# A change to a kernel

A Trainium2 kernel in Tile. Each change is traced through the code before it is run; then its result is given, and at the end why.

## The inputs

From the reference program:

~~~python
D_MODEL = 1024
BATCH = 1
SEQ = 256
DEPTH = 2
DEC_BATCH = 1
DEC_SEQ = 1024
PAST_LEN = 256
GRID_W = 64
N_EVEN = (DEPTH + 1) // 2
N_ODD = DEPTH // 2
EPS = 1e-6
ROPE_BASE = 10000.0
NEG_INF = -1e30
Q_BLOCK = 128
A_HEADS = 16
A_KV_HEADS = 4
A_HEAD_DIM = 64
A_WIDTH = A_HEADS * A_HEAD_DIM
A_KV_WIDTH = A_KV_HEADS * A_HEAD_DIM
WINDOW = 128
BLOCK = 128
B_HEADS = 4
B_HEAD_DIM = 256
B_WIDTH = B_HEADS * B_HEAD_DIM
B_CHUNK = 64
B_CONV = 3
C_HEADS = 16
C_NOPE = 64
C_ROPE = 32
C_VDIM = 64
C_Q_RANK = 384
C_KV_RANK = 256
C_WIDTH = C_HEADS * C_VDIM
AB_SIZES = [A_WIDTH, A_KV_WIDTH, A_KV_WIDTH, A_WIDTH, B_WIDTH, B_WIDTH, B_WIDTH, B_WIDTH, B_WIDTH, 4 * B_HEADS]
AB_IN = sum(AB_SIZES)
AB_SPLITS = [sum(AB_SIZES[:i + 1]) for i in range(len(AB_SIZES) - 1)]
C_SIZES = [C_Q_RANK, C_KV_RANK, C_ROPE, C_WIDTH]
C_IN = sum(C_SIZES)
C_SPLITS = [sum(C_SIZES[:i + 1]) for i in range(len(C_SIZES) - 1)]
kernel_name = "hybrid_dit_swa_mlstm_mla_step"
F32 = jnp.float32
~~~

The reference program's inputs, by name, type and shape:

~~~text
x_prompt: float32 [1, 256, 1024]
x_sample: float32 [1, 1024, 1024]
cache_a_k: float32 [1, 1, 256, 4, 64]
cache_a_v: float32 [1, 1, 256, 4, 64]
state_b_mem: float32 [1, 1, 2, 4, 256, 256]
state_b_norm: float32 [1, 1, 2, 4, 256]
state_b_max: float32 [1, 1, 2, 4]
cache_c_kv: float32 [1, 1, 256, 256]
cache_c_krope: float32 [1, 1, 256, 32]
c: float32 [1, 1024]
c_ctx: float32 [1024]
norm_g: float32 [2, 1024]
w_mod: float32 [2, 1024, 3072]
b_mod: float32 [2, 3072]
w_in_ab: float32 [1, 1024, 7696]
sink_a: float32 [1, 16]
conv_b: float32 [1, 3, 2048]
gate_bias_b: float32 [1, 16]
norm_b: float32 [1, 1024]
w_out_ab: float32 [1, 2048, 1024]
w_in_c: float32 [1, 1024, 1696]
q_norm_c: float32 [1, 384]
w_qb_c: float32 [1, 384, 1536]
kv_norm_c: float32 [1, 256]
w_kvb_c: float32 [1, 256, 2048]
w_out_c: float32 [1, 1024, 1024]
final_norm: float32 [1024]
~~~

## The kernel

This version passes the check below. Parts that the changes do not touch are left out, as marked.

~~~python
# ... lines 1 to 4 stand in the diff
import concourse.bass as bass
import concourse.tile as tile
from concourse import mybir
F32 = mybir.dt.float32
F32R = mybir.dt.float32r
BF16 = mybir.dt.bfloat16
AF = mybir.ActivationFunctionType
ALU = mybir.AluOpType
AX = mybir.AxisListType
PSUM = bass.MemoryType.PSUM
DRAM = bass.MemoryType.DRAM
D = 1024
TS = 1024
TP = 256
T = TS + TP
PAST = 256
NT = T // 128
KD = D // 128
EPS = 1e-6
# ... lines 24 to 65 left out
class Kern:
    def __init__(self, tc, I, O, dbg):
        self.tc, self.nc, self.I, self.O, self.dbg = tc, tc.nc, I, O, dbg
        self.uid = 0
    def nm(self, s):
        self.uid += 1
        return f"{s}_{self.uid}"
    def mm(self, out, lhsT, rhs, start, stop):
        return self.nc.tensor.matmul(out, lhsT, rhs, start=start, stop=stop)
    def tr(self, out, in_):
        p = in_.shape[0]
        self.nc.tensor.transpose(out, in_, self.ident[:p, :p])
    def t(self, pool, shape, dt, tag, bufs=None):
        return pool.tile(shape, dt, tag=tag, name=self.nm(tag), **({"bufs": bufs} if bufs else {}))
    def set_psum(self, **banks):
        for p in getattr(self, "psum", {}).values():
            p.release()
        self.psum = {k: self.tc.alloc_tile_pool(name=self.nm("ps" + k), bufs=n, space=PSUM, reuse_waits="tile")
                     for k, n in banks.items()}
        for p in reversed(list(self.psum)):
            self.psum[p] = self.psum.pop(p)
    def bank(self, k):
        return self.t(self.psum[k], [128, 512], F32, k)
    def ps(self):
        return self.bank("mm" if "mm" in self.psum else "S")
    def psS(self):
        return self.bank("S")
    def psT(self):
        return self.bank("T")
    def psV(self):
        return self.bank("V")
    def dma(self, out, in_):
        f = lambda a: a.bitcast(F32) if a.dtype == F32R else a
        self.nc.sync.dma_start(f(out), f(in_))
    def dma_act(self, out, in_):
        self.nc.scalar.dma_start(out, in_)
def body(tc, I, O, dbg=None, stop_at=None):
    K = Kern(tc, I, O, dbg)
    with ExitStack() as ctx:
        K.const = ctx.enter_context(tc.tile_pool(name="const", bufs=1))
        K.dram = ctx.enter_context(tc.tile_pool(name="dram", bufs=1, space=DRAM))
        K.left = lambda n: tc.alloc_tile_pool(name=n, bufs=1, side="left", reuse_waits="tile")
        K.right = lambda n: tc.alloc_tile_pool(name=n, bufs=1, side="right", reuse_waits="tile")
        K.set_psum(S=6, T=2)
        setup_consts(K)
# ... lines 111 to 123 stand in the diff
    nc, c = K.nc, K.const
    small = c.tile([128, 6, 128], F32, tag="small", name="small")
    K.dma(small, K.I["k_small"].rearrange("p (a f) -> p a f", a=6))
    K.small = small
    K.ident = small[:, 0, :]
    K.mbf = c.tile([128, 3, 128], BF16, tag="mbf", name="mbf")
    nc.vector.tensor_copy(K.mbf[:, 0, :], small[:, 0, :])
    nc.vector.tensor_copy(K.mbf[:, 1:3, :], small[:, 4:6, :])
    K.vpad = c.tile([128, 2, 2], F32, tag="vpad", name="vpad")
    nc.vector.memset(K.vpad, 0.0)
    nc.vector.memset(K.vpad[:, 0, 0:1], 1.0)
    K.mhalf = c.tile([128, 1], F32, tag="mhalf", name="mhalf")
    nc.vector.memset(K.mhalf, -0.5)
def setup_cond(K, sp):
    nc, c = K.nc, K.const
    K.condT = c.tile([128, 16], F32, tag="condT", name="condT")
    crow = sp.tile([16, 128], F32, tag="crow", name="crow")
    cth = sp.tile([16, 128], F32, tag="cth", name="cth")
# ... lines 142 to 144 left out
    nc.vector.scalar_tensor_tensor(crow, cth, 1.0, crow, ALU.add, ALU.mult)
    ps = K.ps()
    K.tr(ps[:, 0:16], crow)
    nc.vector.tensor_copy(K.condT, ps[:, 0:16])
    K.cond4 = c.tile([128, KD, 4], F32R, tag="cond4", name="cond4")
    cv = K.condT.rearrange("p (c k) -> p k c", c=2)
    nc.vector.tensor_copy(K.cond4[:, :, 0:2], cv)
    nc.vector.tensor_sub(K.cond4[:, :, 2:4], cv, K.cond4[:, :, 0:2].bitcast(F32))
    grow = sp.tile([16, 128], F32, tag="grow", name="grow")
    K.dma(grow, K.I["norm_g"].rearrange("l (k p) -> (l k) p", p=128))
    K.gcol = c.tile([128, 16], F32, tag="gcol", name="gcol")
# ... lines 156 to 181 stand in the diff
    B = c.tile([128, 2, 8], F32, tag=f"B{l}", name=f"B{l}")
    for cd in range(2):
        nc.vector.tensor_copy(B[:, cd, :], mv[:, cd, 0, :])
        nc.vector.scalar_tensor_tensor(A[:, cd, :], mv[:, cd, 1, :], 1.0, K.gcol[:, l * 8:(l + 1) * 8],
                                       ALU.add, ALU.mult)
    K.A[l], K.Bm[l] = A, B
class ModBlock:
    def __init__(self, K, l, f0):
        self.K, self.l, self.f = K, l, slice(f0, f0 + 128)
    def load(self, depth):
        K = self.K
        self.w = load_w(K, K.mp, K.I["w_mod"][self.l], [(self.f.start, 128)], 2 * depth, 128, "m", 4, depth)
        self.bm = K.t(K.mp, [4, 128], F32, "bmod", depth)
        K.nc.vector.memset(self.bm, 0.0)
        K.dma(self.bm[0:2], K.I["b_mod"][self.l:self.l + 1, self.f].to_broadcast([2, 128]))
    def run(self):
        K, bm, w = self.K, self.bm, self.w
        ps = K.ps()
        for k in range(KD):
            for i in range(2):
                K.mm(ps[0:4, 0:128], K.cond4[:, k, :], w[k][i], k + i == 0, k + i == KD)
        K.nc.vector.scalar_tensor_tensor(bm, ps[0:4, 0:128], 0.5, bm, ALU.mult, ALU.add)
        K.dma(K.modd[self.l][:, self.f], bm)
class DenseBlock:
    def __init__(self, K, wp, cols, fn, *size, src="w_in_ab"):
        self.K, self.wp, self.cols, self.fn, self.size, self.src, self.w = K, wp, cols, fn, size, src, None
    def load(self):
        if self.w is None:
# ... lines 210 to 215 stand in the diff
    def ask(self, depth):
        while self.mods and len(self.asked) < depth:
# ... lines 218 to 224 stand in the diff
            if step:
                self.ask(depth)
            if self.blocks:
                self.blocks[0].load()
            for cost in b.run():
                self.t += cost
                if step and self.asked and self.t >= step:
# ... lines 232 to 237 stand in the diff
            self.ask(depth)
def mod_cols(K, l, sp):
    nc = K.nc
    rows = K.t(sp, [64, 128], F32, "modrow", 1)
    for a in range(4):
        K.dma(rows[a * 16:(a + 1) * 16, :], K.modd[l][a, 0:2 * D].rearrange("(k p) -> k p", p=128))
    ps = K.psT()
    K.tr(ps[:, 0:64], rows)
    mc = K.t(sp, [128, 64], F32, "modc", 1)
    nc.vector.tensor_copy(mc, ps[:, 0:64])
    nc.vector.tensor_add(mc[:, 0:32], mc[:, 0:32], mc[:, 32:64])
    mod_ab(K, l, mc[:, 0:32].rearrange("p (c a k) -> p c a k", c=2, a=2))
def gate_sum(K, l, sp):
    g = K.t(sp, [16, 2, 128], F32, "gsum", 1)
    for cd in range(2):
        for i in range(2):
            K.dma(g[cd * 8:cd * 8 + 8, i, :], K.modd[l][2 * i + cd, 2 * D:3 * D].rearrange("(k p) -> k p", p=128))
    K.nc.vector.tensor_add(g[:, 0, :], g[:, 0, :], g[:, 1, :])
    K.dma(K.gs[l], g[:, 0, :])
def gate_rows(K, p, l):
    return [gate_row(K, p, l, cd, f"gate{cd}") for cd in range(2)]
def gate_row(K, p, l, cd, tag="gate"):
    t = K.t(p, [128, D], F32, tag, 1)
    K.dma(t, K.gs[l][cd * 8:cd * 8 + 8, :].rearrange("k p -> (k p)").unsqueeze(0).to_broadcast([128, D]))
    return t
def rstd_of(K, pool, ss, n, eps, tag):
    nc = K.nc
    w = ss.shape[1]
    r = K.t(pool, [128, w], F32, tag, 4)
    nc.vector.tensor_scalar(r, ss, 1.0 / n, eps, ALU.mult, ALU.add)
    nc.gpsimd.tensor_tensor(r, r, K.mhalf.to_broadcast([128, w]), ALU.pow)
    return r
def hT_chunk(K, l, ci, xs_tiles, tmp_pool):
    nc = K.nc
    tok0, N = CHUNKS[ci]
    cd = 0 if ci < 2 else 1
    A, B = K.A[l], K.Bm[l]
    for k in range(KD):
        ps = K.psT()
        for i, xs in enumerate(xs_tiles):
            K.tr(ps[:, i * 128:(i + 1) * 128], xs[:, k * 128:(k + 1) * 128])
        t = K.t(tmp_pool, [128, 512], F32, "hT_t", 2)
        nc.vector.tensor_scalar(t[:, 0:N], ps[:, 0:N], A[:, cd, k:k + 1], B[:, cd, k:k + 1], ALU.mult, ALU.add)
        hh = K.hTh[ci][:, k, :]
        hl = K.hTl[ci][:, k, :]
        nc.scalar.copy(hh, t[:, 0:N])
        (nc.gpsimd if k % 3 == 2 else nc.vector).tensor_sub(hl, t[:, 0:N], hh.bitcast(F32))
def xT_chunk(K, ci, xs_tiles, pool):
    N = CHUNKS[ci][1]
    out = []
    for k in range(KD):
# ... lines 289 to 310 stand in the diff
    ss = K.t(pool, [128, 1], F32, "xss", 4)
    nc.scalar.activation(xs, x, AF.Square, accum_out=ss)
    r = rstd_of(K, pool, ss, D, EPS, "xr")
    nc.vector.tensor_scalar(xs, x, r[:, 0:1], None, ALU.mult)
    return xs
def x_src(K, tt):
    if tt < 8:
        return K.I["x_sample"][0, tt * 128:(tt + 1) * 128, :]
    return K.I["x_prompt"][0, (tt - 8) * 128:(tt - 7) * 128, :]
def chunk_of(tt):
    return (tt // 4, tt % 4) if tt < 8 else (2, tt - 8)
def load_w(K, wp, src, cols, bufs=8, width=256, tag="w", kt=2, fbufs=2):
    nc = K.nc
    F = sum(n for _, n in cols)
    out = []
    for a in range(0, KD, kt):
# ... lines 327 to 333 left out
        nc.scalar.copy(wh, wf)
# ... lines 335 to 337 left out
def proj_T(K, w, fs, ci, M=128):
    N = CHUNKS[ci][1]
    ps = K.ps()
    out = ps[0:M, 0:N]
    for k in range(KD):
        wh, wl = w[k]
        h, l = K.hTh[ci][:, k, :], K.hTl[ci][:, k, :]
        a, b = wh[:, fs:fs + M], wl[:, fs:fs + M]
        K.mm(out, a, h, k == 0, False)
        K.mm(out, a, l, False, False)
        K.mm(out, b, h, False, k == KD - 1)
    return ps
def proj_N(K, w, fs, F, tt):
    ci, i = chunk_of(tt)
    s = slice(i * 128, (i + 1) * 128)
    ps = K.ps()
    out = ps[:, 0:F]
    for k in range(KD):
        wh, wl = w[k]
        h, l = K.hTh[ci][:, k, s], K.hTl[ci][:, k, s]
        a, b = wh[:, fs:fs + F], wl[:, fs:fs + F]
        K.mm(out, h, a, k == 0, False)
        K.mm(out, h, b, False, False)
        K.mm(out, l, a, False, k == KD - 1)
# ... lines 362 to 364 left out
def rope(K, pool, ps, P, tok0, N, tab, rot, eng=None):
# ... lines 366 to 373 left out
def split_out(K, pool, src, P, N, scale, dh, dl, eng=None):
    nc = K.nc
    src = src[0:P, 0:N]
    h = K.t(pool, [128, 512], F32R, "so_h", 2)[0:P, 0:N]
    l = K.t(pool, [128, 512], F32R, "so_l", 2)[0:P, 0:N]
    if scale is None:
        nc.scalar.copy(h, src)
        (eng or nc.vector).tensor_sub(l, src, h.bitcast(F32))
    else:
        nc.scalar.mul(h, src, scale)
        nc.vector.scalar_tensor_tensor(l, src, scale, h.bitcast(F32), ALU.mult, ALU.subtract)
    K.dma(dh, h)
    K.dma(dl, l)
def vsplit_out(K, pool, src, ng, dst):
# ... lines 388 to 390 left out
    nc.scalar.copy(t[:, :, 0, :], s)
    nc.vector.tensor_sub(t[:, :, 1, :], s, t[:, :, 0, :].bitcast(F32))
    K.dma(dst, t)
def silu2_out(K, pool, ps, N, dst, tag="sz_th"):
# ... lines 395 to 397 left out
    nc.vector.scalar_tensor_tensor(th, th, 1.0, ps[:, 0:N], ALU.add, ALU.mult)
    K.dma(dst, th if len(dst.shape) == 2 else th.rearrange("p (c t) -> p c t", t=128))
def layer_ab(K):
    nc, I = K.nc, K.I
# ... lines 402 to 405 left out
    d["kh"], d["kl"] = [[dram([128, 1536], F32R, f"k{s}{j}") for j in range(2)] for s in "hl"]
    d["qh"], d["ql"] = [[dram([256, T], F32R, f"q{s}{g}") for g in range(4)] for s in "hl"]
    d["sza"] = [dram([256, T], F32, f"sza{g}") for g in range(4)]
    d["aT"] = [dram([KD, 128, 128], F32, f"aT{t}") for t in range(NT)]
    d["bT"] = [dram([KD, 128, 128], F32, f"bT{t}") for t in range(NT)]
    d["in"] = [dram([NT, 128, 1028], F32, f"in{h}") for h in range(4)]
    d["st"] = [dram([NT, 128, 1024], F32, f"st{h}") for h in range(4)]
    d["sd"] = [dram([NT, 128, 256], F32R, f"sd{h}") for h in range(4)]
    d["g"] = dram([4, NT, 2, 3, 128], F32, "grow")
    K.hTh, K.hTl = [], []
    hp = right("hT0")
    for ci, (t0, N) in enumerate(CHUNKS):
        K.hTh.append(hp.tile([128, KD, N], F32R, tag=f"hh{ci}", name=f"hTh{ci}"))
        K.hTl.append(hp.tile([128, KD, N], F32R, tag=f"hl{ci}", name=f"hTl{ci}"))
    wp = K.wp = right("w0")
    sp = left("start")
    setup_cond(K, sp)
# ... lines 423 to 443 stand in the diff
    for h in range(4):
        blocks += b_proj(K, wp, tp, h)
    mp = K.mp = left("mod")
    K.tp = gtp = left("gtmp")
    dense.run(1, 5.2, 2)
    gates(K, gp, gtp, gt)
    dense.run(5, 5.2, 2)
    dense.finish(2)
    gtp.release()
    mp.release()
# ... lines 454 to 469 stand in the diff
    K.dma(rtab, I["k_ropea"].rearrange("p (a t) -> p a t", a=2))
# ... lines 471 to 488 stand in the diff
    p = right("wo1")
# ... lines 490 to 510 stand in the diff
        K.hTh.append(hp.tile([128, KD, N], F32R, tag=f"hh{ci}", name=f"h1Th{ci}"))
        K.hTl.append(hp.tile([128, KD, N], F32R, tag=f"hl{ci}", name=f"h1Tl{ci}"))
    wp = K.w1 = right("w1")
    sp = right("cst")
    K.cblocks = c_blocks(K)
# ... lines 516 to 522 stand in the diff
        if i == CHUNKS[ci][1] // 128 - 1:
            hT_chunk(K, 1, ci, xst, sp)
            xst = []
    sp.release()
    p.release()
def load_wout(K, p, src, ks):
    nc = K.nc
    stage = [K.t(p, [128, D], F32, "o_y", 2) for _ in range(2)]
    out = [[p.tile([128, D], F32R, tag=f"{t}{i}", name=K.nm(t)) for t in ("woh", "wol")] for i in range(len(ks))]
    for i, (k, (wh, wl)) in enumerate(zip(ks, out)):
        wf = stage.pop(0) if stage else K.t(p, [128, D], F32, "o_y", 2)
        K.dma(wf, src[k * 128:(k + 1) * 128, :])
# ... lines 535 to 543 stand in the diff
    for src in srcs:
        n = sum(src[i + 2] - src[i + 1] for i in range(0, len(src), 3))
        a = K.t(p, [128, nk, 128], F32, "o_a", 2)[:, 0:n, :]
        o = 0
        for i in range(0, len(src), 3):
            m = src[i + 2] - src[i + 1]
            K.dma(a[:, o:o + m, :], src[i][src[i + 1]:src[i + 2]].rearrange("k p t -> p k t"))
            o += m
        ah = K.t(p, [128, nk, 128], F32R, "o_ah", 2)[:, 0:n, :]
        al = K.t(p, [128, nk, 128], F32R, "o_al", 2)[:, 0:n, :]
        nc.scalar.copy(ah, a)
        nc.vector.tensor_sub(al, a, ah.bitcast(F32))
        parts += [(ah[:, k, :], al[:, k, :]) for k in range(n)]
    last = len(parts) - 1
    for n in range(2):
        sl = slice(n * 512, (n + 1) * 512)
        ps = K.ps()
        for i, ((ah, al), (wh, wl)) in enumerate(zip(parts, wt)):
            K.mm(ps, ah, wh[:, sl], i == 0, False)
# ... lines 563 to 569 stand in the diff
    for tt in range(NT):
        ps = proj_N(K, wt, 0, 272, tt)
        blk = tt if tt < 8 else tt + 2
        vsplit_out(K, tp, ps[:, 0:256], 4, d["vhl"][blk])
        nc.vector.tensor_copy(gt[:, tt, :], ps[:, 256:272])
        if tt >= 8:
            v = K.t(tp, [128, 512], F32, "rp_s", 2)[:, 0:256]
            nc.vector.tensor_copy(v, ps[:, 0:256])
            K.dma(K.O["new_cache_a_v"][0, 0, (tt - 8) * 128:(tt - 7) * 128].rearrange("t g d -> t (g d)"), v)
        yield 3
# ... lines 580 to 583 left out
def a_keys(K, wt):
    nc, I, d, tp, rtab = K.nc, K.I, K.d, K.tp, K.rtab
    for j in range(2):
        for ci, (t0, N) in enumerate(CHUNKS):
            ps = proj_T(K, wt, j * 128, ci)
# ... lines 589 to 591 left out
            else:
# ... lines 593 to 595 left out
                pt = K.psT()
                for a in range(2):
                    K.tr(pt[:, a * 128:(a + 1) * 128], kr[:, a * 128:(a + 1) * 128])
                ko = K.t(tp, [128, 512], F32, "rp_s", 2)[:, 0:256].rearrange("p (a f) -> p a f", a=2)
                nc.vector.tensor_copy(ko, pt[:, 0:256].rearrange("p (a f) -> p a f", a=2))
                K.dma(
                    K.O["new_cache_a_k"][0, 0, :, 2 * j:2 * j + 2, :].rearrange("(a p) g d -> p a (g d)", p=128), ko)
            yield 5
        ck = K.t(tp, [128, 512], F32, "rp_s", 2)[:, 0:256].rearrange("p (a f) -> p a f", a=2)
        K.dma(ck, I["cache_a_k"][0, 0, :, 2 * j:2 * j + 2, :].rearrange("(a p) g d -> p a (g d)", p=128))
        pt = K.psT()
        for a in range(2):
            K.tr(pt[:, a * 128:(a + 1) * 128], ck[:, a, :])
        split_out(K, tp, pt[:, 0:256], 128, 256, 0.125, d["kh"][j][:, 1024:1280], d["kl"][j][:, 1024:1280])
def a_sinks(K, ap):
    nc = K.nc
    K.sink = ap.tile([128, 16], F32, tag="sink", name="sink")
    K.dma(K.sink, K.I["sink_a"].to_broadcast([128, 16]))
def a_proj(K, wp, g):
    d = K.d
    def q(wt):
        for ci, (t0, N) in enumerate(CHUNKS):
            for j in range(2):
                ps = proj_T(K, wt, j * 128, ci)
# ... lines 620 to 622 left out
                yield 5
    def z(wt):
        for ci, (t0, N) in enumerate(CHUNKS):
            for j in range(2):
                ps = proj_T(K, wt, j * 128, ci)
                silu2_out(K, K.tp, ps, N, d["sza"][g][j * 128:(j + 1) * 128, t0:t0 + N], "rp_s")
                yield 5
    return [DenseBlock(K, wp, [(o + g * 256, 256)], f, 6, 272) for o, f in ((O_QA, q), (O_ZA, z))]
def a_attn(K, ap, g):
# ... lines 632 to 634 left out
    for nm in ("kh", "kl"):
# ... lines 636 to 638 left out
        kk.append(t)
# ... lines 640 to 642 left out
    for b in range(NT):
        ts_ = slice(b * 128, (b + 1) * 128)
        qs = K.t(ap, [128, 4, 128], F32R, "att_q", 2)
        for half, nm in enumerate(("qh", "ql")):
# ... lines 647 to 660 left out
        for pr in range(2):
            P = K.t(ap, [128, 2, 648], F32, "att_p", 6)
            PP.append(P)
            nm = K.t(ap, [128, 2], F32, "att_nm", 4)
            den = K.t(ap, [128, 2], F32, "att_den", 4)
            for hi in range(2):
# ... lines 667 to 680 left out
                nc.scalar.activation(P[:, hi, off - 128:641], S[:, off:769], AF.Exp, bias=nm[:, hi:hi + 1],
                                     accum_out=den[:, hi:hi + 1])
# ... lines 683 to 692 left out
        for hh in range(4):
# ... lines 694 to 708 left out
def gates(K, pp, gp, gt):
    nc, I = K.nc, K.I
# ... lines 711 to 717 left out
    s = gp.tile([128, NT, 2, 4], F32, tag="gs", name="gs")
# ... lines 719 to 744 left out
    for src, dst in ((GI, LI), (GF, LF)):
# ... lines 746 to 756 left out
    B = gp.tile([36, T], F32, tag="gB", name="gB")
# ... lines 758 to 764 left out
        for rows, rev in ((f, False), (b, True)):
# ... lines 766 to 769 left out
    O = K.O["new_state_b_max"]
# ... lines 771 to 807 left out
    for dr in range(2):
# ... lines 809 to 812 left out
    K.w0 = pp.tile([128, 2, 4, NT], F32, tag="w0b", name="w0b")
# ... lines 814 to 816 left out
    K.cols = []
    for nm, src in (("cv", v), ("cws", ws), ("cem", M)):
        col = pp.tile([128, NT, 36], F32, tag=nm, name=nm)
        ps = K.psT()
# ... lines 821 to 826 left out
    K.cw = pp.tile([128, 3, 16], F32, tag="cw", name="cw")
    ps = K.psT()
# ... lines 829 to 834 left out
    K.nb = pp.tile([128, 8], F32, tag="nb", name="nb")
    ps = K.psT()
# ... lines 837 to 863 left out
        for tt in range(NT):
# ... lines 865 to 872 left out
        for tt in range(NT):
# ... lines 874 to 879 left out
        for ci, (t0, N) in enumerate(CHUNKS):
# ... lines 881 to 887 left out
def mlstm(K, bp, h):
    nc, I, d = K.nc, K.I, K.d
    cv, cws, cem = K.cols
    st, kept = {}, {}
    def new_state(dr, sample):
        C = K.t(bp, [128, 2, 258], F32, "C", 4)
# ... lines 894 to 913 left out
    def step(c, dr, sample, first, last, other, turn=False):
# ... lines 915 to 922 left out
        K.dma(g[:, i:], d["g"][h, c, dr, i:].unsqueeze(0).to_broadcast([128, 3 - i, 128]))
        kT, qT = [X[:, o:o + 256].bitcast(F32).rearrange("p (j t) -> p j t", j=2) for o in (0, 256)]
        vh, vl = X[:, 512:770], X[:, 770:1028]
        if other:
            sf = K.t(bp, [128, 512], F32, "st", 3)
            sd = K.t(bp, [128, 2, 2, 128], F32R, "sd", 2)
            prep(c, dr, kT, qT, g[:, 0:2, :], sf[:, 0:256], sd)
            sh, sl = sd[:, 1, 0, :], sd[:, 1, 1, :]
# ... lines 931 to 934 left out
        else:
            sz = K.t(bp, [128, 512], F32, "stz", 2)
            if not turn:
                sf = K.t(bp, [128, 512], F32, "st", 3)
                K.dma(sf, d["st"][h][c][:, 0:512])
                sd = K.t(bp, [128, 2, 128], F32R, "sdr", 2)
                K.dma(sd, d["sd"][h][c].rearrange("p (a f) -> p a f", a=2))
            K.dma(sz, d["st"][h][c][:, 512:1024])
            sh, sl = sd[:, 0, :], sd[:, 1, :]
        col = 32 * dr + h
        H = K.psS()
        out = H[:, 0:258]
        K.mm(out, sh, vh, True, False)
        K.mm(out, sh, vl, False, False)
        zero = first and not sample
        K.mm(out, sl, vh, False, zero)
        key = (dr, sample)
        if first:
            st[key] = new_state(dr, sample)
        C = st[key]
        if not zero:
            qw = K.t(bp, [128, 2, 128], F32, "qw", 2)
            nc.gpsimd.tensor_mul(qw, qT, g[:, 2, :].unsqueeze(1).to_broadcast([128, 2, 128]))
            qh = K.t(bp, [128, 2, 128], F32R, "qh", 2)
            ql = K.t(bp, [128, 2, 128], F32R, "ql", 2)
            nc.scalar.copy(qh, qw)
# ... lines 961 to 963 left out
            nc.scalar.copy(Ch, C)
            nc.vector.tensor_sub(Cl, C, Ch.bitcast(F32))
            for j in range(2):
                K.mm(out, qh[:, j, :], Ch[:, j, :], False, False)
                K.mm(out, qh[:, j, :], Cl[:, j, :], False, False)
                K.mm(out, ql[:, j, :], Ch[:, j, :], False, j == 1)
        if not (sample and last):
# ... lines 971 to 973 left out
            nc.scalar.mul(kh, km, ws)
            nc.vector.scalar_tensor_tensor(kl, km, ws, kh.bitcast(F32), ALU.mult, ALU.subtract)
            dC = [K.psS() for _ in range(2)]
            for j in range(2):
                o = dC[j][:, 0:258]
                K.mm(o, kh[:, j * 128:(j + 1) * 128], vh, True, False)
                K.mm(o, kh[:, j * 128:(j + 1) * 128], vl, False, False)
                K.mm(o, kl[:, j * 128:(j + 1) * 128], vh, False, True)
            for j in range(2):
                if zero:
                    nc.vector.tensor_copy(C[:, j, :], dC[j][:, 0:258])
                else:
                    nc.vector.scalar_tensor_tensor(C[:, j, :], C[:, j, :], K.w0[:, dr, h, c:c + 1], dC[j][:, 0:258],
                                                   ALU.mult, ALU.add)
        r = K.t(bp, [128, 1], F32, "hr", 4)
        nc.vector.tensor_scalar(r, out[:, 256:257], -1.0, cem[:, c, col:col + 1], ALU.mult, ALU.max)
        nc.vector.tensor_max(r, out[:, 256:257], r)
        nc.vector.reciprocal(r, r)
        if other:
            nc.scalar.activation(sf[:, 256:512], out[:, 0:256], AF.Copy, scale=r[:, 0:1])
            if not turn:
                K.dma(d["st"][h][c][:, 0:512], sf)
            return
        tho, sz = sz[:, 0:256], sz[:, 256:512].rearrange("p (j t) -> p j t", j=2)
        hh = K.t(bp, [128, 256], F32, "hh", 2)
        nc.vector.scalar_tensor_tensor(hh, out[:, 0:256], r[:, 0:1], sf[:, 256:512], ALU.mult, ALU.add)
        nc.vector.scalar_tensor_tensor(hh, tho, 1.0, hh, ALU.add, ALU.mult)
        ss = K.t(bp, [128, 1], F32, "hss", 4)
        nc.scalar.activation(tho, hh, AF.Square, accum_out=ss)
        rs = rstd_of(K, bp, ss, 256, 4 * EPS, "hrs")
        nc.scalar.mul(hh, hh, rs[:, 0:1])
        pt = K.psT()
        for j in range(2):
            K.tr(pt[:, j * 128:(j + 1) * 128], hh[:, j * 128:(j + 1) * 128])
        for j in range(2):
            nc.vector.scalar_tensor_tensor(sz[:, j, :], pt[:, j * 128:(j + 1) * 128],
                                           K.nb[:, 2 * h + j:2 * h + j + 1], sz[:, j, :], ALU.mult, ALU.mult)
        K.dma(d["bT"][c][2 * h:2 * h + 2].rearrange("j p t -> p j t"), sz)
# ... lines 1012 to 1028 stand in the diff
            K.dma(K.O["new_state_b_norm"][0, 0, dr, h].rearrange("(j p e) -> p j e", p=128, e=1),
                              C[:, :, 256:257])
    return first, second
class Mlstm:
    def __init__(self, K, bp, h):
        self.first, self.second = mlstm(K, bp, h)
QSC = float((64 + 32) ** -0.5)
def c_blocks(K):
    d = K.dc = {}
    dram = lambda shape, dt, n: K.t(K.dram, shape, dt, n)
    d["qr"] = [[dram([128, T], F32R, f"cqr{s}{j}") for j in range(4)] for s in range(2)]
    d["kr"] = [dram([32, 1536], F32R, f"ckr{s}") for s in range(2)]
    d["sz"] = [dram([128, T], F32, f"csz{j}") for j in range(8)]
    d["aT"] = [dram([KD, 128, 256], F32, f"caT{c}") for c in range(5)]
    def z_block(z, wt):
        for ci, (t0, N) in enumerate(CHUNKS):
            for j in range(2):
                ps = proj_T(K, wt, j * 128, ci)
                silu2_out(K, K.w1, ps, N, d["sz"][2 * z + j][:, t0:t0 + N])
                yield 5
    def u_block(b, wt):
        for ci, (t0, N) in enumerate(CHUNKS):
            for i in range(N // 128):
                tt = t0 // 128 + i
                ps = proj_N(K, wt, 0, 336, tt)
                K.nc.scalar.copy(K.u[tt][:, b * 336:b * 336 + 336], ps[:, 0:336])
                if b:
                    u_norm(K, tt)
                yield 4
# ... lines 1058 to 1060 left out
    z = [block(672 + 256 * i, 256, partial(z_block, i)) for i in range(4)]
    u = [block(336 * i, 336, partial(u_block, i)) for i in range(2)]
    return [z[0]] + u + z[1:]
def u_norm(K, tt):
    nc, u, p = K.nc, K.u[tt], K.cu
    ss = K.t(p, [128, 2], F32, "uss", 3)
    jk = K.t(p, [128, 384], F32, "ujk", 1)
    nc.scalar.activation(jk, u[:, 0:384], AF.Square, accum_out=ss[:, 0:1])
    nc.scalar.activation(jk[:, 0:256], u[:, 384:640], AF.Square, accum_out=ss[:, 1:2])
    r = K.t(p, [128, 2], F32, "ur", 3)
    nc.vector.tensor_scalar(r[:, 0:1], ss[:, 0:1], 1.0 / 384, EPS, ALU.mult, ALU.add)
    nc.vector.tensor_scalar(r[:, 1:2], ss[:, 1:2], 1.0 / 256, EPS, ALU.mult, ALU.add)
    nc.gpsimd.tensor_tensor(r, r, K.mhalf.to_broadcast([128, 2]), ALU.pow)
    nc.vector.tensor_scalar(u[:, 0:384], u[:, 0:384], r[:, 0:1], None, ALU.mult)
    nc.vector.tensor_scalar(u[:, 384:640], u[:, 384:640], r[:, 1:2], None, ALU.mult)
    if tt >= 8:
        rows = slice((tt - 8) * 128, (tt - 7) * 128)
        K.dma(K.O["new_cache_c_krope"][0, 0, rows, :], u[:, 640:672])
        cko = K.t(p, [128, 256], F32, "cko", 1)
        nc.vector.tensor_mul(cko, u[:, 384:640], K.kvb)
        K.dma(K.O["new_cache_c_kv"][0, 0, rows, :], cko)
def k_rope(K, ci):
    t0, N = CHUNKS[ci] if ci < 3 else (0, 256)
    pt = K.psT()
    for i in range(N // 128):
        K.tr(pt[0:32, i * 128:(i + 1) * 128], K.cc[:, i, 256:288] if ci == 3 else K.u[t0 // 128 + i][:, 640:672])
    src = rope(K, K.cu, pt, 32, t0, N, K.rtab, ROT8) if ci < 2 else pt
    o = (0, 512, 1280, 1024)[ci]
    split_out(K, K.cu, src[0:32, 0:N], 32, N, None, *[K.dc["kr"][s][:, o:o + N] for s in range(2)])
def split_sb(K, src, h, l, scale=None):
    nc = K.nc
    if scale is None:
        nc.scalar.copy(h, src)
        nc.vector.tensor_sub(l, src, h.bitcast(F32))
    else:
        nc.scalar.mul(h, src, scale)
        nc.vector.scalar_tensor_tensor(l, src, scale, h.bitcast(F32), ALU.mult, ALU.subtract)
def layer_c(K):
    nc, I, d = K.nc, K.I, K.dc
# ... lines 1100 to 1104 left out
    K.kvb = cu.tile([128, 256], F32, tag="kvb", name="kvb")
    K.dma(K.kvb, I["kv_norm_c"].to_broadcast([128, 256]))
    K.rtab = cu.tile([128, 2, TS], F32, tag="rtabc", name="rtabc")
    K.cc = cu.tile([128, 2, 288], F32, tag="cc", name="cc")
    K.u = [cu.tile([128, 672], F32, tag=f"u{t}", name=f"u{t}") for t in range(NT)]
    dense = Dense(K.cblocks, [])
    dense.run(1)
# ... lines 1112 to 1115 left out
    ps = K.psT()
    K.tr(ps[:, 0:5], qnr)
    nc.vector.tensor_scalar(ncol[:, 0:3], ps[:, 0:3], QSC, None, ALU.mult)
    nc.vector.tensor_copy(ncol[:, 3:5], ps[:, 3:5])
    dense.run(2)
# ... lines 1121 to 1123 left out
    dense.run(3)
# ... lines 1125 to 1127 left out
    cq = [[lp.tile([128, 3, N], F32R, tag=f"cq{s}{c}", name=f"cq{s}{c}") for c, (_, N) in enumerate(CHUNKS)]
# ... lines 1129 to 1132 left out
    C = Mla(K, wp, cq, ckv)
    C.add_set(sets[0])
    C.weights_v(0)
    C.weights(0)
    sp = left("cqr")
    wr = [sp.tile([128, 3, 512], F32R, tag=f"wr{s}", name=f"wr{s}") for s in range(2)]
    for k in range(3):
        v = [t[:, k, :].rearrange("p (h c) -> p h c", h=16) for t in wr]
        nc.scalar.copy(v[0], wq[:, k, :, 64:96])
        nc.gpsimd.tensor_sub(v[1], wq[:, k, :, 64:96], v[0].bitcast(F32))
    for ci, (t0, N) in enumerate(CHUNKS):
        for k in (0, 1, 2, 3, 4):
            pt = K.psT()
            for i in range(N // 128):
                K.tr(pt[:, i * 128:(i + 1) * 128], K.u[t0 // 128 + i][:, k * 128:(k + 1) * 128])
            if k < 3:
                dst = [t[ci][:, k, :] for t in cq]
            else:
                o = 256 if ci == 2 else 0
                dst = [t[ci][:, k - 3, o:o + N] for t in ckv]
            split_sb(K, pt[:, 0:N], *dst, scale=ncol[:, k:k + 1])
        if ci == 2:
            for k in range(2):
                pt = K.psT()
                for i in range(2):
                    K.tr(pt[:, i * 128:(i + 1) * 128], K.cc[:, i, k * 128:(k + 1) * 128])
                split_sb(K, pt[:, 0:256], *[t[2][:, k, 0:256] for t in ckv])
        for q in range(4):
            ps = K.ps()
            C.products(ps[:, 0:N], [t[:, :, q * 128:(q + 1) * 128] for t in wr], [t[ci] for t in cq], 3)
# ... lines 1163 to 1165 left out
    sp.release()
    cu.release()
    ap = C.ap = left("catt")
    C.add_queries(ap)
    C.add_values(ap, sets[1])
    for c in range(3):
        C.keys(0, c)
    C.queries(0, 0)
    for c in range(3):
        for i in range(2):
            C.values(0, c, i)
    C.add_set(ap)
    K.set_psum(S=3, T=3, V=1, mm=1)
    for p in range(7):
        C.pair(p, C.fill(p))
    fin = {}
    def start_fin():
        for pool in (sets[1], sets[0], wp, lp):
            pool.release()
        p = fin["p"] = right("fin")
        fin["w"] = load_wout(K, p, I["w_out_c"][0], range(KD))
        fin["fn"] = p.tile([128, D], F32, tag="fn", name="fn")
        K.dma(fin["fn"], I["final_norm"].unsqueeze(0).to_broadcast([128, D]))
    def out(tt):
        p = fin["p"]
# ... lines 1191 to 1206 stand in the diff
    K.ps = K.psS
    for tt in range(4, NT):
        out(tt)
    fin["p"].release()
    ap.release()
class Mla:
    SLOTS = ((3, 4, 5), (0, 1, 2), (3, 5, 0), (4, 6, 1), (0, 2, 4), (3, 5, 1), (4, 6, 3), (0, 2, 1))
    def __init__(self, K, wp, cq, ckv):
        self.K, self.wp, self.cq, self.ckv = K, wp, cq, ckv
        self.w, self.KV, self.Q, self.queue = {}, [], [], []
        self.wv = {}
        self.use, self.ahead, self.tail = self.uses(), 0, None
    def add_set(self, pool):
        K, kr, n = self.K, self.K.dc["kr"], len(self.KV)
# ... lines 1221 to 1226 left out
        self.KV.append(keys)
    def add_values(self, *pools):
# ... lines 1229 to 1233 left out
        self.V = {(p, c): tiles[i] for p, row in enumerate(self.SLOTS) for c, i in enumerate(row)}
    def add_queries(self, pool):
        K = self.K
        for c, (_, N) in enumerate(CHUNKS):
            t = [[pool.tile([128, N], F32R, tag=f"cQ{c}{par}{s}", name=f"cQ{c}{par}{s}") for s in range(2)]
                 for par in range(2)]
            for s in range(2):
                K.nc.scalar.mul(t[1][s][0:32, :], K.small.rearrange("p a f -> p (a f)")[0:32, 0:N], 0.0)
            self.Q.append(t)
    def weights(self, p):
        K, wp, nc = self.K, self.wp, self.K.nc
# ... lines 1245 to 1248 left out
        q = [K.t(wp, [128, 3, 2, 64], F32R, f"wq{s}", 1) for s in "hl"]
        nc.scalar.copy(q[0], wq[:, :, :, 0:64])
        nc.gpsimd.tensor_sub(q[1], wq[:, :, :, 0:64], q[0].bitcast(F32))
        kk = [K.t(wp, [128, 2, 2, 64], F32R, f"wk{s}", 1) for s in "hl"]
        nc.scalar.copy(kk[0], wk[:, :, :, 0])
        nc.gpsimd.tensor_sub(kk[1], wk[:, :, :, 0], kk[0].bitcast(F32))
        self.w[p] = [[t.rearrange("p k h c -> p k (h c)") for t in w] for w in (q, kk)]
    def weights_v(self, q):
        K, wp, nc = self.K, self.wp, self.K.nc
        vv = [K.t(wp, [128, 2, 4, 64], F32R, f"wv{s}", 1) for s in "hl"]
        for i in range(2):
# ... lines 1260 to 1263 left out
            nc.scalar.copy(h, wk[:, :, :, 1])
            nc.gpsimd.tensor_sub(l, wk[:, :, :, 1], h.bitcast(F32))
        self.wv[q] = [t.rearrange("p k h c -> p k (h c)") for t in vv]
    def products(self, out, st, mv, kt):
        for k in range(kt):
            for i, (a, b) in enumerate(((0, 0), (0, 1), (1, 0))):
                self.K.mm(out, st[a][:, k, :], mv[b][:, k, :], k + i == 0, k == kt - 1 and i == 2)
    def spread(self, ps, dst, cols):
        for par in range(2):
            r = slice(par * 64, par * 64 + 64)
            split_sb(self.K, ps[r], *[t[r, cols] for t in dst[par]])
    def keys(self, p, c):
        ps = self.K.ps()
        self.products(ps, self.w[p][1], [t[c] for t in self.ckv], 2)
        self.spread(ps, self.KV[p % 2], slice(c * 512, (c + 1) * 512))
    def values(self, q, c, i):
        K = self.K
        ps = K.ps()
        for j in range(2):
            s = slice((2 * i + j) * 128, (2 * i + j + 1) * 128)
            self.products(ps[:, j * 256:(j + 1) * 256], [t[c][:, :, s] for t in self.ckv], self.wv[q], 2)
        src = ps.rearrange("p (j g h d) -> p j g h d", j=2, g=2, h=2)
# ... lines 1286 to 1288 left out
    def queries(self, p, ci):
        K, (t0, N) = self.K, CHUNKS[ci]
        ps = K.ps()
        self.products(ps[:, 0:N], self.w[p][0], [t[ci] for t in self.cq], 3)
        self.spread(ps[:, 0:N], self.Q[ci], slice(0, N))
# ... lines 1294 to 1297 left out
    def fill(self, p):
        q = (p + 1) // 2
        f = [(0, partial(self.queries, p, 1)), (2, partial(self.queries, p, 2)), (4, partial(self.weights, p + 1))]
# ... lines 1301 to 1309 left out
        for _ in self.scores(p):
# ... lines 1311 to 1325 left out
    def scores(self, p):
        K, nc, ap, keys = self.K, self.K.nc, self.ap, self.KV[p % 2]
        for t0, par in ((t0, par) for t0 in range(0, T, 256) for par in range(2)):
            sample = t0 < TS
            ci = t0 // 512
            rows = slice(0, 128 if par else 96)
# ... lines 1332 to 1343 left out
            def finish(b):
                st = K.t(ap, [128, 8], F32, "cst", 4)
                nm, wt, dw, rd = st[:, 0:1], st[:, 1:4], st[:, 4:7], st[:, 7:8]
# ... lines 1347 to 1368 left out
            def one(b, c):
# ... lines 1370 to 1373 left out
                nc.scalar.activation(P[b, c], S, AF.Exp, bias=mx[:, b, c:c + 1],
                                     accum_out=den[:, b, c:c + 1])
# ... lines 1376 to 1393 left out
    def uses(self):
        K, nc = self.K, self.K.nc
        pending = None
        o = sz = None
        while True:
# ... lines 1399 to 1407 left out
            kb0, nk = (0, 10) if t0 < TS else (10, 2)
            av = K.psV()
            for i in range(0, nk, 2):
# ... lines 1411 to 1422 left out
                def pending(i=i, ph=ph, pl=pl, av=av, p=p, par=par, t0=t0, kb0=kb0, nk=nk, o=o, sz=sz):
                    for k in range(2):
                        sl = slice(k * 256, (k + 1) * 256)
# ... lines 1426 to 1445 left out
def kernel(**inputs):
# ... lines 1447 to 1449 left out
    arrays, I, O = {}, {}, {}
    feeds = {n: np.ascontiguousarray(inputs[n]) for n in _INS}
    feeds.update(_constants())
    for n, a in feeds.items():
        arrays[f"in_{n}"] = a
        I[n] = nc.dram_tensor(f"in_{n}", a.shape, mybir.dt.from_np(a.dtype), kind="ExternalInput").ap()
    for n, shape in _OUTS:
        O[n] = nc.dram_tensor(f"out_{n}", shape, F32, kind="ExternalOutput").ap()
# ... lines 1458 to 1461 left out
~~~

## The check

Each version is built for the chip and then run in the instruction-level simulator with its race detector on. The run must end, and the outputs must be finite and agree with the reference within bounds. A version can fail by a data race, a semaphore race, a deadlock, NaN or inf, wrong values, a read of memory that it has not written, or a refusal by the build. The simulator fills memory that was never written with NaN and refuses most reads of bytes that still belong to an earlier tile. Tile gives a tile its slot at its first write; tiles of one tag take their slots in the order in which the code first writes them, while other ready work may be reordered; a deadlock over slots is found when the kernel is built.

## Change 1, to the kernel above

~~~diff
--- before.py
+++ after.py
@@ -1,4 +1,4 @@
-import math
+import itertools
 from contextlib import ExitStack
 from functools import partial
 import numpy as np
@@ -111,13 +111,14 @@
         layer_ab(K)
         layer_c(K)
         K.set_psum()
-def pipelined(gens, ahead=1):
+def pipelined(gens, ahead):
     waiting = []
     for g in gens:
         for use in g:
             waiting.append(use)
             if len(waiting) > ahead:
                 waiting.pop(0)()
+            yield
     for use in waiting:
         use()
 def setup_consts(K):
@@ -156,26 +157,35 @@
     ps = K.ps()
     K.tr(ps[:, 0:16], grow)
     nc.vector.tensor_copy(K.gcol, ps[:, 0:16])
+    brow = sp.tile([16, 128], F32, tag="brow", name="brow")
+    K.dma(brow, K.I["b_mod"][0, 0:2 * D].rearrange("(k p) -> k p", p=128))
+    K.bcol = sp.tile([128, 16], F32, tag="bcol", name="bcol")
+    ps = K.ps()
+    K.tr(ps[:, 0:16], brow)
+    nc.vector.tensor_copy(K.bcol[:, 0:8], ps[:, 0:8])
+    nc.vector.tensor_scalar(K.bcol[:, 8:16], ps[:, 8:16], 1.0, None, ALU.add)
     K.modd = [K.t(K.dram, [4, 3 * D], F32, f"modd{l}") for l in range(2)]
     K.gs = [K.t(K.dram, [16, 128], F32, f"gs{l}") for l in range(2)]
     K.A = [None, None]
     K.Bm = [None, None]
-def mod_start(K, wpool, wbufs):
-    nc, l, blk = K.nc, 0, 256
+def mod_start(K, pool, k):
+    nc, l, c = K.nc, 0, K.const
+    if k == 0:
+        K.A[l], K.Bm[l] = [c.tile([128, 2, 8], F32, tag=f"{n}{l}", name=f"{n}{l}") for n in "AB"]
+    ps = K.ps()
+    for i in range(2):
+        w = K.t(pool, [128, KD, 128], F32, "wm", 3)
+        f = slice(i * D + k * 128, i * D + (k + 1) * 128)
+        K.dma(w, K.I["w_mod"][l, :, f].rearrange("(k p) f -> p k f", p=128))
+        for j in range(KD):
+            K.mm(ps[0:2, i * 128:(i + 1) * 128], K.condT[:, j:16:8], w[:, j, :], j == 0, j == KD - 1)
+    rows = K.t(pool, [2, 256], F32, "mrow", 3)
+    nc.scalar.mul(rows, ps[0:2, 0:256], 0.5)
     pc = K.ps()
-    for f0 in range(0, 2 * D, blk):
-        w = K.t(wpool, [128, KD, blk], F32, "wm", wbufs)
-        K.dma(w, K.I["w_mod"][l, :, f0:f0 + blk].rearrange("(k p) f -> p k f", p=128))
-        ps = K.ps()
-        for k in range(KD):
-            K.mm(ps[0:2, 0:blk], K.condT[:, k:16:8], w[:, k, :], k == 0, k == KD - 1)
-        bm = K.t(wpool, [2, blk], F32, "bmod", 2)
-        K.dma(bm, K.I["b_mod"][l:l + 1, f0:f0 + blk].to_broadcast([2, blk]))
-        nc.vector.scalar_tensor_tensor(bm, ps[0:2, 0:blk], 0.5, bm, ALU.mult, ALU.add)
-        for i in range(blk // 128):
-            k = f0 // 128 + i
-            K.tr(pc[:, 2 * k:2 * k + 2], bm[:, i * 128:(i + 1) * 128])
-    mod_ab(K, l, pc[:, 0:32].rearrange("p (a k c) -> p c a k", a=2, k=KD))
+    for i in range(2):
+        K.tr(pc[:, 2 * i:2 * i + 2], rows[:, i * 128:(i + 1) * 128])
+    nc.vector.tensor_scalar(K.Bm[l][:, :, k], pc[:, 0:2], K.bcol[:, k:k + 1], None, ALU.add)
+    nc.vector.tensor_scalar(K.A[l][:, :, k], pc[:, 2:4], K.bcol[:, 8 + k:9 + k], K.gcol[:, k:k + 1], ALU.add, ALU.mult)
 def mod_ab(K, l, mv):
     nc, c = K.nc, K.const
     A = c.tile([128, 2, 8], F32, tag=f"A{l}", name=f"A{l}")
@@ -210,6 +220,14 @@
             self.w = load_w(self.K, self.wp, self.K.I[self.src][0], self.cols, *self.size)
     def run(self):
         yield from self.fn(self.w)
+def weave(main, n, side, total, lag=0):
+    spent = 0
+    for i in range(n):
+        next(main, None)
+        while spent * n < (i + 1 - lag) * total:
+            spent += next(side, total)
+    for _ in side:
+        pass
 class Dense:
     def __init__(self, blocks, mods):
         self.blocks, self.mods, self.asked, self.t = blocks, mods, [], 0
@@ -218,7 +236,10 @@
             m = self.mods.pop(0)
             m.load(depth)
             self.asked.append(m)
-    def run(self, n, step=0, depth=1):
+    def run(self, *args):
+        for _ in self.stream(*args):
+            pass
+    def stream(self, n, step=0, depth=1):
         for _ in range(n):
             b = self.blocks.pop(0)
             b.load()
@@ -232,6 +253,7 @@
                     self.asked.pop(0).run()
                     self.ask(depth)
                     self.t = max(0, self.t - step)
+                yield cost
     def finish(self, depth):
         while self.asked:
             self.asked.pop(0).run()
@@ -289,22 +311,20 @@
         ps = K.psT()
         for i, xs in enumerate(xs_tiles):
             K.tr(ps[:, i * 128:(i + 1) * 128], xs[:, k * 128:(k + 1) * 128])
-        t = K.t(pool, [128, 512], F32, "hT_t", 10)[:, 0:N]
+        t = K.t(pool, [128, N], F32, f"xT{ci}", 8)
         if k % 2:
             K.nc.vector.tensor_copy(t, ps[:, 0:N])
         else:
             K.nc.scalar.copy(t, ps[:, 0:N])
         out.append(t)
     return out
-def xT_mod(K, l, ci, xT):
+def xT_mod(K, l, ci, k, t):
     nc = K.nc
     cd = 0 if ci < 2 else 1
-    A, B = K.A[l], K.Bm[l]
-    for k, t in enumerate(xT):
-        hh, hl = K.hTh[ci][:, k, :], K.hTl[ci][:, k, :]
-        nc.vector.tensor_scalar(t, t, A[:, cd, k:k + 1], B[:, cd, k:k + 1], ALU.mult, ALU.add)
-        nc.scalar.copy(hh, t)
-        (nc.gpsimd if k % 3 == 2 else nc.vector).tensor_sub(hl, t, hh.bitcast(F32))
+    hh, hl = K.hTh[ci][:, k, :], K.hTl[ci][:, k, :]
+    nc.vector.tensor_scalar(t, t, K.A[l][:, cd, k:k + 1], K.Bm[l][:, cd, k:k + 1], ALU.mult, ALU.add)
+    nc.scalar.copy(hh, t)
+    (nc.gpsimd if (k + ci) % 2 else nc.vector).tensor_sub(hl, t, hh.bitcast(F32))
 def norm_x(K, pool, x, bufs=5):
     nc = K.nc
     xs = K.t(pool, [128, D], F32, "xs", bufs)
@@ -423,21 +443,32 @@
     def load_x(ci):
         xs = []
         for tt in range(CHUNKS[ci][0] // 128, (CHUNKS[ci][0] + CHUNKS[ci][1]) // 128):
-            x = K.t(sp, [128, D], F32, "xin", 3)
+            x = K.t(sp, [128, D], F32, "xin", 8)
             K.dma(x, x_src(K, tt))
-            xs.append(norm_x(K, sp, x, 6))
+            ss = K.t(sp, [128, 1], F32, "xss", 4)
+            jk = K.t(sp, [128, D], BF16, "xjk", 1)
+            nc.scalar.activation(jk, x, AF.Square, accum_out=ss)
+            r = rstd_of(K, sp, ss, D, EPS, "xr")
+            nc.vector.tensor_scalar(x, x, r[:, 0:1], None, ALU.mult)
+            xs.append(x)
         return xs
-    xT = xT_chunk(K, 0, load_x(0), sp)
-    mod_start(K, sp, 3)
-    xT_mod(K, 0, 0, xT)
+    xT = []
     gt = K.const.tile([128, NT, 16], F32, tag="gt", name="gt")
     mods = [ModBlock(K, 0, 2 * D + f) for f in range(0, D, 128)]
     mods += [ModBlock(K, 1, f) for f in range(0, 3 * D, 128)]
     blocks = [DenseBlock(K, wp, [(O_VA, 256), (O_G, 16)], partial(a_values, K, gt), 6, 272)]
     dense = Dense(blocks, mods)
-    blocks[0].load()
-    for ci in (1, 2):
-        xT_mod(K, 0, ci, xT_chunk(K, ci, load_x(ci), sp))
+    todo = []
+    for k in range(3):
+        xT.append(xT_chunk(K, k, load_x(k), sp))
+    for k in range(KD):
+        mod_start(K, sp, k)
+        todo += [(ci, k) for ci in range(len(xT))]
+        for ci, j in todo:
+            xT_mod(K, 0, ci, j, xT[ci][j])
+        todo = []
+        if k == 3:
+            blocks[0].load()
     sp.release()
     gp = left("gates")
     tp = right("bproj")
@@ -454,16 +485,13 @@
     K.set_psum(S=3, mm=2, V=1, T=2)
     bp = left("mls")
     ml = [Mlstm(K, bp, h) for h in range(4)]
-    for h in range(4):
-        ml[h].first()
+    for h in range(3):
+        weave(ml[h].first(), 10, dense.stream(3), 90)
         if h == 0:
             mod_cols(K, 1, bp)
             for l in range(2):
                 gate_sum(K, l, bp)
-        if h < 3:
-            dense.run(3)
-            ml[h].second()
-            dense.run(2)
+        weave(ml[h].second(), 10, dense.stream(2), 60)
     tp.release()
     tp = K.tp = right("aproj")
     rtab = K.rtab = tp.tile([128, 2, TS], F32, tag="rtab", name="rtab")
@@ -471,18 +499,14 @@
     blocks.append(DenseBlock(K, wp, [(O_KA, 256)], partial(a_keys, K), 6, 272))
     for g in range(4):
         blocks += a_proj(K, wp, g)
-    dense.run(2)
-    ml[3].second()
-    dense.run(1)
+    weave(ml[3].first(), 10, dense.stream(2), 60)
+    weave(ml[3].second(), 10, dense.stream(2), 2*30)
     bp.release()
     K.set_psum(D=2, mm=1, V=1, T=2)
     ap = left("att")
     a_sinks(K, ap)
-    attn = lambda *gs: pipelined([a_attn(K, ap, g) for g in gs], 2)
-    attn(0)
-    dense.run(3)
-    attn(1)
-    dense.run(3)
+    attn = pipelined([a_attn(K, ap, g) for g in range(4)], 2)
+    weave(attn, 2 * NT, dense.stream(5), 150, 1)
     tp.release()
     wp.release()
     hp.release()
@@ -490,21 +514,26 @@
     w = I["w_out_ab"][0]
     ks = [8, 9, 10, 11, 12, 13, 14, 15, 0, 1, 2, 3]
     wt = load_wout(K, p, w, ks)
-    attn(2, 3)
     K.y1 = [K.t(K.dram, [128, D], F32, f"y1_{t}") for t in range(NT)]
     K.y2 = [K.t(K.dram, [128, D], F32, f"y2_{t}") for t in range(NT)]
     gate = gate_rows(K, p, 0)
-    for tt in range(NT):
-        srcs = [(d["bT"][tt], 0, 6), (d["bT"][tt], 6, 8, d["aT"][tt], 0, 4)]
-        y = out_tile(K, p, srcs, wt, gate[0 if tt < 8 else 1], x_src(K, tt), 6)
-        K.dma(K.y1[tt], y)
+    def first_part(tts):
+        for tt in tts:
+            srcs = [(d["bT"][tt], 0, 6), (d["bT"][tt], 6, 8, d["aT"][tt], 0, 4)]
+            K.dma(K.y1[tt], out_tile(K, p, srcs, wt, gate[0 if tt < 8 else 1], x_src(K, tt), 6))
+            yield 1
+    weave(attn, 2 * NT + 1, first_part(range(9)), 9, 7)
+    banks = itertools.cycle((partial(K.bank, "mm"), K.psT, K.psT))
+    K.ps = lambda: next(banks)()
+    for _ in first_part(range(9, NT)):
+        pass
     p.release()
     ap.release()
     gp.release()
+    del K.ps
     K.set_psum(S=5, T=3)
     p = left("wo2")
     wt = load_wout(K, p, w, range(4, 8))
-    gate = gate_rows(K, p, 0)
     hp = K.hp1 = right("hT1")
     K.hTh, K.hTl = [], []
     for ci, (t0, N) in enumerate(CHUNKS):
@@ -516,7 +545,9 @@
     K.cblocks[0].load()
     xst = []
     for tt in range(NT):
-        y = out_tile(K, p, [(d["aT"][tt], 4, 8)], wt, gate[0 if tt < 8 else 1], K.y1[tt], 4)
+        if tt in (0, 8):
+            gate = gate_row(K, p, 0, tt // 8)
+        y = out_tile(K, p, [(d["aT"][tt], 4, 8)], wt, gate, K.y1[tt], 4, xb=2)
         K.dma(K.y2[tt], y)
         xst.append(norm_x(K, sp, y, 4))
         ci, i = chunk_of(tt)
@@ -535,9 +566,9 @@
         nc.scalar.copy(wh, wf)
         (nc.gpsimd if i % 3 else nc.vector).tensor_sub(wl, wf, wh.bitcast(F32))
     return out
-def out_tile(K, p, srcs, wt, gate, res, nk):
+def out_tile(K, p, srcs, wt, gate, res, nk, each=None, xb=1, fast=False):
     nc = K.nc
-    x = K.t(p, [128, D], F32, "o_x", 1)
+    x = K.t(p, [128, D], F32, "o_x", xb)
     K.dma(x, res)
     y = K.t(p, [128, D], F32, "o_y", 2)
     parts = []
@@ -563,7 +594,9 @@
             K.mm(ps, ah, wl[:, sl], False, False)
             K.mm(ps, al, wh[:, sl], False, i == last)
         nc.vector.tensor_mul(y[:, sl], ps, gate[:, sl])
-        nc.gpsimd.tensor_add(y[:, sl], y[:, sl], x[:, sl])
+        (nc.vector if fast else nc.gpsimd).tensor_add(y[:, sl], y[:, sl], x[:, sl])
+        if each:
+            each(sl, y, x)
     return y
 def a_values(K, gt, wt):
     nc, I, d, tp = K.nc, K.I, K.d, K.tp
@@ -1012,17 +1045,25 @@
     def first():
         for i in range(4):
             step(i, 0, True, i == 0, False, True, i == 3)
+            yield
             step(7 - i, 1, True, i == 0, False, True, i == 3)
             if i == 1:
+                yield
                 step(8, 0, False, True, False, True)
+                yield
                 step(9, 1, False, True, False, True)
+            yield
     def second():
         for i in range(4, 8):
             step(i, 0, True, False, i == 7, False, i == 4)
+            yield
             step(7 - i, 1, True, False, i == 7, False, i == 4)
             if i == 5:
+                yield
                 step(9, 0, False, False, True, False)
+                yield
                 step(8, 1, False, False, True, False)
+            yield
         for dr in range(2):
             C = st[(dr, False)]
             K.dma(K.O["new_state_b_mem"][0, 0, dr, h].rearrange("(j p) e -> p j e", p=128), C[:, :, 0:256])
@@ -1191,16 +1232,17 @@
         if tt in (0, 8):
             fin["gate"] = gate_row(K, p, 1, tt // 8)
         src = d["aT"][tt // 2][:, :, (tt % 2) * 128:(tt % 2) * 128 + 128]
-        y = out_tile(K, p, [(src, 0, 4), (src, 4, 8)], fin["w"], fin["gate"], K.y2[tt], 4)
-        ss = K.t(p, [128, 1], F32, "fss", 3)
-        sq = K.t(p, [128, D], F32, "o_x", 1)
-        nc.scalar.activation(sq, y, AF.Square, accum_out=ss)
-        r = rstd_of(K, p, ss, D, EPS, "fr")
-        nc.vector.scalar_tensor_tensor(y, y, r[:, 0:1], fin["fn"], ALU.mult, ALU.mult)
-        if tt < 8:
-            K.dma(K.O["y_sample"][0, tt * 128:(tt + 1) * 128, :], y)
-        else:
-            K.dma(K.O["y_prompt"][0, (tt - 8) * 128:(tt - 7) * 128, :], y)
+        dst = K.O["y_sample"][0, tt * 128:(tt + 1) * 128] if tt < 8 else K.O["y_prompt"][0, (tt - 8) * 128:(tt - 7) * 128]
+        ss = K.t(p, [128, 4], F32, "fss", 3)
+        def square(sl, y, x):
+            nc.scalar.activation(x[:, sl], y[:, sl], AF.Square, accum_out=ss[:, sl.start // 512:sl.start // 512 + 1])
+        y = out_tile(K, p, [(src, 0, 4), (src, 4, 8)], fin["w"], fin["gate"], K.y2[tt], 4, square, fast=tt == NT - 1)
+        nc.vector.tensor_add(ss[:, 2:3], ss[:, 0:1], ss[:, 1:2])
+        r = rstd_of(K, p, ss[:, 2:3], D, EPS, "fr")
+        for n in range(0, D, 512):
+            sl = slice(n, n + 512)
+            nc.vector.scalar_tensor_tensor(y[:, sl], y[:, sl], r[:, 0:1], fin["fn"][:, sl], ALU.mult, ALU.mult)
+            K.dma(dst[:, sl], y[:, sl])
     C.pair(7, [(0, partial(C.queries, 7, 1)), (2, partial(C.queries, 7, 2)), (7, start_fin), (24, partial(out, 0)),
                (29, partial(out, 1)), (34, partial(out, 2)), (39, partial(out, 3))])
     C.finish()
~~~

### Trace

1. Diff in order.
 - Import: `math` out, `itertools` in.
 - `pipelined` becomes a generator.
 - `setup_cond`: `brow`, `bcol` in `sp`; two more S banks.
 - `mod_start` works per k: tags `wm`, `mrow`, columns of `K.A[0]`, `K.Bm[0]`.
 - `weave` and `Dense.stream` added.
 - `xT_chunk` tags `xT{ci}` with 8 slots; `xT_mod` per (ci, k); `xin` 8 slots, `xjk` bf16.
 - mLSTM `first`/`second` become generators, woven with dense blocks; attention likewise; `first_part` woven with attention; `K.ps` overridden, then deleted.
 - `out_tile`: `xb`, `each`, `fast`. Final `out` squares and stores by halves.

2. `setup_cond`. `brow` row k holds `b_mod[0, k*128 ...]`, k = 0..15. Its transpose gives columns 0..7 as shift and 8..15 as scale plus 1. All 16 columns are written before `mod_start`, and `sp` lives until after the k loop. Closed.

3. `mod_start`, k=0: for i=0, f = 0..127; for i=1, f = 1024..1151. Each i is a full start-to-stop group of 8 matmuls into `ps[0:2, i*128:...]`. Does the second start damage the first? The Trainium skill's PSUM page says `first_mm` clears bits and not data, and the first group is already finished. Rows times 0.5 are transposed to `pc[:, 0:2]` and `pc[:, 2:4]`, each column one condition. B = pc + bcol[k]; A = (pc + bcol[8+k]) * gcol[k]. The old form was (0.5x + b + 1) * g, so they are the same. For k=3 and k=7 only the column changes. The pointer scalars are both fp32, and each operation has one PSUM input. Closed.

4. Input phase space, since `sp` grows. Bytes per partition, with the `w0` tags taken from the call arguments (their lines are left out):
 - const: about 5056.
 - `hT0`: 2 * 8 * 1280 * 4 = 81920.
 - `w0`: (6 + 6 + 2) * 2176 = 30464.
 - `sp`: rows 2048, bcol 64, wm 12288, mrow 3072, xin 32768, small 256, xjk 2048, xT 16384 + 16384 + 8192 = 40960; sum 93504.
 The total is 210944 against about 208 KiB. It fits narrowly on the printed evidence.

5. Slots of `xin`: chunks take 4 + 4 + 2 = 10 tiles. Tiles 9 and 10 take the slots of chunk 0, whose transposes are issued earlier by `xT_chunk(0)`. `xT{ci}` gets exactly 8 tiles, one for each k. `xjk` is written only by ScalarE and never read; the accumulator `ss` is fp32. No cycle here.

6. `xT_mod`: for k, the three chunks read `A[:, cd, k:k+1]` after that column's write. The GpSimd subtract has only SBUF operands. All 24 (ci, k) pairs are covered. Closed.

7. Dense block accounting. 1 + 20 blocks; `run(1)` and `run(5)` take six, leaving 15. Three heads take 3 + 2 each, giving 15, so all b blocks have run before `tp.release()`, because `weave` drains `side`. Then 9 remain: KA, q0 | z0, q1 | z1, q2, z2, q3, z3. These are consumed 2 + 2 + 5. Closed.

8. Attention: are q and z ready? With the printed slot counts (`att_p` 6, two per block, ahead 2), a group gives one use per block, although the yield line is left out. Group 0 needs q0, z0: done. Group 1 starts at the 11th `next`. With lag 1 at i=9, `spent*20 < 9*150` drives spent to at least 67, so z1 (30) is done. The total is 40 yields, plus one `next` for the tail: 2*NT + (2*NT + 1) = 41. The tail of `pipelined` therefore runs.

9. `first_part` with lag 7: tile 0 is emitted at i=7, the 28th `next`. It reads `aT[tt][0:4]`, groups 0 and 1, whose last uses (18, 19) ran at nexts 21 and 22. Chunks 4..8 are read only in the `wo2` loop. Closed.

10. How far does `weave` drive an mLSTM generator? It runs `for i in range(n): next(main, None)` with n=10, then drains only `side`. Yields of `first`: i=0 gives 2, i=1 gives 2 + 2 = 4, i=2 gives 2, i=3 gives 2; sum 10. Nothing follows the last yield, so all ten steps run.

11. Yields of `second`: i=4 gives 2, i=5 gives 4, i=6 gives 2, i=7 gives 2; sum 10. The tenth `next` executes the last `step(0, 1, ...)` and stops at the yield ending i=7. After that yield stands `for dr in range(2):` with `C = st[(dr, False)]`, the `K.dma(K.O["new_state_b_mem"]...)` and the `K.dma(K.O["new_state_b_norm"]...)`. Does anything make an eleventh call? Both call sites are `weave(ml[h].second(), 10, ...)` and `weave(ml[3].second(), 10, ...)`; the generator object is held nowhere else. `for _ in side` touches the dense stream only. So the tail is never traced, for any of the four heads.

12. Does another line write those outputs? `gates` prints only `new_state_b_max`. In the printed code the two tail DMAs are the only writers. Before the change `ml[h].second()` was a plain call and executed them. Both output tensors therefore keep whatever the simulator put there, which by the check's rule for unwritten memory is NaN. No instruction in the kernel reads them, so no read inside the run is refused.

13. Rest, briefly. `K.ps` as an instance attribute is removed by `del K.ps`, exposing the method again. `square` writes over x's half after the add has read it, and fills `ss` columns 0 and 1 before the sum reads them; each half of y is stored after scaling. `math` appears in no printed line.

14. Weighing. The input-phase space is narrow but adds up, and the interleavings hold. The fault certain on every schedule is step 11: the state memory and norm outputs are never stored. The build and the run should finish, and the finiteness check should meet NaN in `new_state_b_mem` and `new_state_b_norm`. Were output buffers zeroed instead, it would show as wrong values.

Verdict before the run: it produces NaN or inf (chance of passing: 4 in 100).

### Result

The version produced NaN or inf.

~~~text
output 0 (1, 256, 1024): relative error 4.860e-06 (under 2e-2 is asked for); farthest at (0, 204, 516): 4.4090094566345215 for 4.41012716293335
output 1 (1, 1024, 1024): relative error 1.549e-05 (under 2e-2 is asked for); farthest at (0, 122, 312): 4.263705253601074 for 4.271036624908447
output 2 (1, 1, 256, 4, 64): relative error 4.515e-07 (under 2e-2 is asked for); farthest at (0, 0, 67, 3, 30): -3.768756628036499 for -3.76875376701355
output 3 (1, 1, 256, 4, 64): relative error 4.548e-07 (under 2e-2 is asked for); farthest at (0, 0, 182, 1, 35): 1.7678977251052856 for 1.767901062965393
output 4 (1, 1, 2, 4, 256, 256): relative error nan (under 2e-2 is asked for); farthest at (0, 0, 0, 0, 0, 0): nan for 0.010409212671220303; 524288 of 524288 elements are not finite
output 5 (1, 1, 2, 4, 256): relative error nan (under 2e-2 is asked for); farthest at (0, 0, 0, 0, 0): nan for 0.062387485057115555; 2048 of 2048 elements are not finite
output 6 (1, 1, 2, 4): relative error 6.465e-07 (under 2e-2 is asked for); farthest at (0, 0, 0, 0): 0.841120183467865 for 0.8411188125610352
output 7 (1, 1, 256, 256): relative error 1.364e-06 (under 2e-2 is asked for); farthest at (0, 0, 244, 149): -3.3053951263427734 for -3.3054144382476807
output 8 (1, 1, 256, 32): relative error 1.353e-06 (under 2e-2 is asked for); farthest at (0, 0, 32, 4): 2.1652252674102783 for 2.1652307510375977
~~~

## Trying a fix

Steps 11 and 12 found it: ten `next` calls stop at the tenth yield of `second`, before its stores. Outputs 4 and 5, with 524288 and 2048 non-finite elements, are `new_state_b_mem` and `new_state_b_norm`, wholly unwritten for all four heads.

~~~diff
--- before.py
+++ after.py
@@ -1064,5 +1064,6 @@
                 yield
                 step(8, 1, False, False, True, False)
-            yield
+            if i < 7:
+                yield
         for dr in range(2):
             C = st[(dr, False)]
~~~

`second` now yields nine times, so the tenth `next` runs `step(0, 1, ...)` and continues through both state stores before the generator ends. Both call sites are covered, before the next head claims the four `C` slots and before `bp.release()`. No tile is added and the dense pacing keeps its counts. The stores existed in the passing kernel, and the other seven outputs already agree, so a hidden second fault is unlikely. Chance of passing: 96 in 100.

The patched version passed the check.

The run confirms that letting the tenth `next` run past i=7 to the stores closes the fault; the patched version was not run on a chip. This is a cure: the stores stay where they stood, after all steps of `second`. It gives up one `yield`, behind which only the stores stood, and keeps the weaving and both calls with 10. `first` also ends on a yield, but nothing follows it.

## Why change 1 failed

The deciding rule is Python's: code after a yield runs only when the generator is resumed again, and `weave` resumes `main` a fixed number of times and afterwards drains only `side`. Before the change `ml[h].second()` was a plain call that ran to its end, so the stores were always traced. A chip would be harmed too: the failing program holds no write of either output, whatever those bytes then contain (not run).

The trace in hindsight. The forecast was right, and steps 10, 11 and 12 decided it: ten yields, ten calls, and a tail holding the only writers of two outputs. One side remark is false: step 1 says that `setup_cond` takes two more S banks, while the diff adds a single `ps = K.ps()` there, for `brow`; nothing in the verdict rests on it. Step 4 used tag widths inferred from call arguments, and step 8 inferred one use per block from the `att_p` slots because the yield line is left out. The patched version keeps both arrangements and passed, so it builds in the space there is and its attention order holds in the simulator; the inferred figures themselves were not printed. Step 14 left open NaN against zeroed buffers; the message shows NaN.

To carry over. When a plain function becomes a generator driven by a fixed number of `next` calls, count its yields and check whether statements after the last one, such as output stores, are ever reached.
